# A change to a kernel

A Trainium2 kernel in raw Bass. Each change is traced through the code before it is run; then its result is given, and at the end why.

## The inputs

From the reference program:

~~~python
D_MODEL = 1024
BATCH = 1
SEQ = 256
DEPTH = 2
N_MIXERS = 2
N_A = (DEPTH + 1) // N_MIXERS
N_B = DEPTH // N_MIXERS
S5_WIDTH = D_MODEL
S5_GROUP = 16
S5_GROUPS = S5_WIDTH // S5_GROUP
S5_STATE = 64
S5_CHUNK = 128
S5_DT_MIN = 1e-3
S5_DT_MAX = 1e-1
N_HEADS = 8
HEAD_DIM = D_MODEL // N_HEADS
ATTN_WIDTH = N_HEADS * HEAD_DIM
MOBA_BLOCK = 256
MOBA_TOPK = 3
Q_BLOCK = 128
ROPE_THETA = 500000.0
ROT_DIM = HEAD_DIM // 4
D_FF = 2816
MACARON_WEIGHT = 0.5
EPS = 1e-6
GRID_W = 64
HEAD_DIM_2 = 64
ROPE_THETA_2 = 10000.0
NEG_INF = -1e30
A_HEADS = 8
A_KV_HEADS = 2
B_HEADS = 8
B_BRANCHES = ((128, 1), (512, 4), (2048, 16))
NUM_BUCKETS = 32
REL_MAX_DISTANCE = 1024
C_HEADS = 16
C_Q_RANK = 256
C_KV_RANK = 128
C_NOPE_DIM = 64
C_ROPE_DIM = 32
C_V_DIM = 64
D_FF_2 = 4 * D_MODEL
A_Q_W = A_HEADS * HEAD_DIM_2
A_KV_W = A_KV_HEADS * HEAD_DIM_2
B_W = B_HEADS * HEAD_DIM_2
AB_IN_W = A_Q_W + 2 * A_KV_W + 3 * B_W
AB_OUT_IN = A_Q_W + B_W
C_QK_DIM = C_NOPE_DIM + C_ROPE_DIM
def setup_inputs(seed=0):
    out = dict(first_inputs(seed))
    for name, value in second_inputs(seed + 1).items():
        if name != "x":
            out[name + "_2"] = value
    return out
def setup_inputs(seed=0):
    import zlib
    import numpy as np
    out = dict(_drawn_inputs(seed))
    spreads = {}
    factors = {'ffn_norm': 3.06,
     'mix_norm': 4.856,
     's5_a_re': 8.0,
     'moba_q_norm': 8.0,
     'moba_k_norm': 8.0,
     'norm_mix_g_2': 7.587,
     'norm_mlp_g_2': 2.716,
     'a_q_norm_g_2': 8.0,
     'a_k_norm_g_2': 8.0,
     'rel_bias_2': 3.854,
     'c_q_norm_g_2': 8.0,
     'c_kv_norm_g_2': 8.0,
     'final_norm_g_2': 2.713}
    for name, (base, spread) in spreads.items():
        noise = np.random.default_rng([zlib.crc32(name.encode()), seed]).standard_normal(out[name].shape)
        drawn = base * np.exp(spread * noise) if base else spread * noise
        out[name] = __import__('jax').numpy.asarray(drawn.astype(out[name].dtype))
    for name, factor in factors.items():
        out[name] = (out[name] * factor).astype(out[name].dtype)
    return out
~~~

## The kernel

This version passes the check below. Parts that the changes do not touch are left out, as marked.

~~~python
from contextlib import ExitStack
import numpy as np
import concourse.bass as bass
from concourse import mybir
ALU = mybir.AluOpType
ACT = mybir.ActivationFunctionType
AX = mybir.AxisListType
F32 = mybir.dt.float32
F32R = mybir.dt.float32r
BF16 = mybir.dt.bfloat16
P = 128
T = 256
# ... lines 13 to 28 left out
STAGES = [("ffn0", 3 * FFN_IT), ("s5", 12), ("ffn1", 3 * FFN_IT), ("ffn2", 3 * FFN_IT), ("moba", 16),
          ("ffn3", 3 * FFN_IT), ("ab", 13), ("mlp0", 2 * MLP_IT), ("mla", 9), ("mlp1", 2 * MLP_IT)]
FIRST = {}
# ... lines 32 to 55 left out
def build(nc, wstream, xT, params, tgain, s5b, s5c, causal, onehot, logn, relb, out, scratch,
# ... lines 57 to 64 left out
    def sb(name, shape, dt=F32, where=None):
        size = (2 if dt == BF16 else 4) * int(np.prod(shape[1:]))
        off = at[0] if where is None else where
        if where is None:
# ... lines 69 to 72 left out
    with ctx:
# ... lines 74 to 163 left out
        def at_iter(base, per, i):
            return base if i is None else i * per + base
# ... lines 166 to 207 left out
        for st, rows in TOK.items():
# ... lines 209 to 225 left out
        for hs in HEADS.values():
            for n, hd in enumerate(hs):
                hd["n_bias"] = sum(x["bias"] is not None for x in hs[:n])
# ... lines 229 to 250 left out
        def evacuated(st, c):
            if c["v"]:
                return S(st + "_evac"), sum(x["v"] is not None for x in TOK[st][:c["q"] + 1])
# ... lines 254 to 261 left out
        def _(sp):
            def load(n, i, slot):
                if i is not None or n >= NSLOT:
                    sp.wait_ge(S("wlo_ready"), at_iter(n - NSLOT + 1, NSLOT, i))
                src = wstream[n] if i is None else wstream[bass.ds(i * NSLOT + n, 1)].rearrange("o p c -> (o p) c")
                sp.dma_start(raw[:, slot, :], src).then_inc(S(f"raw_landed{slot}"), 16)
            def load_half(n, half):
                c = slice(half * CH // 2, (half + 1) * CH // 2)
                sp.dma_start(raw[:, n, c], wstream[n][:, c])\
                    .then_inc(S(f"half_landed{n}" if half == 0 else f"raw_landed{n}"), 16)
            def load_x(b):
                t = slice(2 * b, 2 * b + 2)
                sp.dma_start(h[:, t, :], xT.rearrange("(k p) t -> p k t", p=P)[:, t, :]).then_inc(S(f"x_loaded{b}"), 16)
            load_half(0, 0)
            sp.dma_start(par[:, 0:C_SD], params[:, 0:C_SD]).then_inc(S("gains_loaded"), 16)
            load_x(0)
            load_x(1)
            load_half(0, 1)
            load_x(2)
            load_x(3)
            load_half(1, 0)
            load_half(1, 1)
            sp.dma_start(par[:, C_SD:C_END], params[:, C_SD:C_END]).then_inc(S("par_loaded"), 16)
            load(2, None, 2)
            F5 = FIRST["s5"]
            with sp.Fori(0, F5 // NSLOT) as i:
                for n in range(NSLOT):
                    load(NSLOT + n, i, n)
            def one(n):
                load(n, None, n % NSLOT)
            def store_u(q):
                sp.wait_ge(S("s5_u"), q + 1)
                for x in range(2):
                    sp.dma_start(turned_u[x, 2 * q:2 * q + 2].rearrange("j i c e t -> (c e) (j i) t"),
                                 sq[64 * x:64 * x + 64, 2 * q:2 * q + 2, :].rearrange("p j (i t) -> p (j i) t", i=NPH))\
                        .then_inc(S("s5_ustored"), 16)
            def load_u(q):
                sp.wait_ge(S("s5_ustored"), 32 * (q + 1))
                for x in range(2):
                    sp.dma_start(uP[64 * x:64 * x + 64, 2 * q:2 * q + 2, :, :].rearrange("p j e t -> p j (e t)"),
                                 turned_u[x, 2 * q:2 * q + 2].rearrange("j i c e t -> (i c) j (e t)"))\
                        .then_inc(S("s5_uturned"), 16)
            def store_k():
                sp.wait_ge(S("s5_kc"), 2)
                for r in range(4):
                    sp.dma_start(turned_k[:, :, :, r, :].rearrange("g c j n -> (g c) j n"),
                                 us[32 * r:32 * r + 32, :, :].rearrange("p m (j n) -> p (m j) n", n=64))\
                        .then_inc(S("s5_kstored"), 16)
            def load_k():
                sp.wait_ge(S("s5_kstored"), 64)
                sp.wait_ge(S("s5_kcleared"), 1)
                for g in range(2):
                    for l in range(NPH):
                        row = 64 * g + 16 * l
                        sp.dma_start(Kp[row:row + 16, :, 16 * l:64],
                                     turned_k[g].rearrange("c j r n -> c (j r) n")[:, :, 0:64 - 16 * l])\
                            .then_inc(S("s5_kturned"), 16)
            def turn_y(j):
                sp.wait_ge(S("s5_g"), j + 1)
                sp.dma_start(turned_y[j].rearrange("x m c e t -> (x m c) (e t)"), gs[:, j % 2, :])\
                    .then_inc(S("s5_ystored"), 16)
                sp.wait_ge(S("s5_ystored"), 16 * (j + 1))
                for x in range(2):
                    sp.dma_start(sq[64 * x:64 * x + 64, j, :].rearrange("p (m t) -> p m t", m=NPH),
                                 turned_y[j, x].rearrange("m c e t -> (c e) m t")).then_inc(S("s5_yturned"), 16)
            one(F5 + 3)
            one(F5 + 4)
            sp.wait_ge(S("hidden_lo_ready"), FFN_IT)
            sp.dma_start(gs[:, 0, 0:KT * 16], params[:, C_DD:C_ALL]).then_inc(S("dd_loaded"), 16)
# ... lines 331 to 339 stand in the diff
            store_u(2)
            load_u(2)
            one(F5 + 8)
            store_u(3)
            load_u(3)
            one(F5 + 9)
            for j in range(KT):
                turn_y(j)
            one(F5 + 10)
            one(F5 + 11)
            with sp.Fori(F5 // NSLOT + 3, N_CHUNKS // NSLOT - 1) as i:
                for n in range(NSLOT):
                    load(NSLOT + n, i, n)
            sp.wait_ge(S("wlo_ready"), N_CHUNKS - NSLOT + 1)
            sp.dma_start(raw[:, N_CHUNKS % NSLOT, :], wstream[0]).then_inc(S(f"raw_landed{N_CHUNKS % NSLOT}"), 16)
            for pairs in ((0, 2), (2, 3), (3, 4)):
                t = slice(2 * pairs[0], 2 * pairs[1])
                sp.wait_ge(S("out_ready"), pairs[1])
                sp.dma_start(out.rearrange("(k p) t -> p k t", p=P)[:, t, :], h[:, t, :]).then_inc(S("out_stored"), 16)
            sp.wait_ge(S("out_stored"), 48)
        @block.gpsimd
        def _(pool):
            n_chain = [0]
            def chain(ins):
                n_chain[0] += 1
                ins.then_inc(S("pool_chain"), 1)
                pool.wait_ge(S("pool_chain"), n_chain[0])
            def norm_scale(k):
                for b in range(4):
                    pool.wait_ge(S("squared"), 4 * k + b + 1)
                    if b:
                        chain(pool.tensor_tensor(sq[:, 0:2, :], sq[:, 0:2, :], sq[:, 2 * b:2 * b + 2, :], ALU.add))
                    else:
                        chain(pool.tensor_tensor(sq[:, 0, :], sq[:, 0, :], power[:, 2:3].to_broadcast([P, T]), ALU.add))
                pool.tensor_tensor(sq[:, 0, :], sq[:, 0, :], sq[:, 1, :], ALU.add).then_inc(S("ss_summed"), 1)
                if token_major(k):
                    pool.wait_ge(S("ms_copied"), [n for n in range(k + 1) if token_major(n)].index(k) + 1)
                    pool.tensor_tensor(rtok[:, :], rtok[:, :], power[:, 0:1].to_broadcast([P, TT]), ALU.pow)\
                        .then_inc(S("rtok_ready"), 1)
            def token_rows(st):
                rows = [c for c in TOK[st] if c["dst"]]
                def roots(c):
                    b = c["n_dst"] % NROW
                    hn, w, _g = c["norm"]
                    pool.wait_ge(S(st + "_sq"), c["n_norm"] + 1)
                    ms = tred[b][:, :, 0:hn]
                    chain(pool.tensor_scalar(ms, ms, 1.0 / w, EPS, ALU.mult, ALU.add))
                    pool.tensor_tensor(trr[b][:, :, 0:hn], ms,
                                       power[:, 0:1].unsqueeze(2).to_broadcast([P, TT, hn]), ALU.pow)\
                        .then_inc(S(st + "_root"), 1)
                def turn_pairs(c):
                    b = c["n_dst"] % NROW
                    c0, hn, w, table, half = c["rope"]
                    pool.wait_ge(S(st + "_normed"), normed_upto(st, c))
                    cos, sin = rope(table, half)
                    x = tk[b][:, :, c0:c0 + hn * w].rearrange("p t (h d) -> p t h d", h=hn)
                    rope_steps(pool, chain, x, tsq[b][:, :, :].rearrange("p t c -> p (t c)"), cos, sin, half)
                    if c["dup"]:
                        for t in range(TT):
                            chain(pool.tensor_copy(
                                tsq[b][:, t, :].rearrange("p (v e d) -> p v e d", v=2, e=2),
                                tk[b][:, t, 0:128].rearrange("p (v d) -> p v d", v=2).unsqueeze(2)
                                .to_broadcast([P, 2, 2, 64])))
                    if c["dst"][0] == "ckv":
                        chain(pool.memset(krp[:, :, 0:64], 0.0))
                        chain(pool.tensor_copy(krp[:, :, 64:96], tk[b][:, :, 128:160]))
                    pool.nop().then_inc(S(st + "_roped"), 1)
                for n, c in enumerate(rows):
                    follows_norm = n > 0 and rows[n - 1]["norm"]
                    if c["norm"] and not follows_norm:
                        roots(c)
                    if n + 1 < len(rows) and c["norm"] and rows[n + 1]["norm"]:
                        roots(rows[n + 1])
                    if c["rope"]:
                        turn_pairs(c)
# ... lines 415 to 527 left out
        def _(pe):
# ... lines 529 to 538 left out
            def proj(n, i, bank, operand=None, wait_k=None, first_k=0, stop_k=None, after_fp32=False):
                ohi, olo = operand or (xhi, xlo)
                slot = n % NSLOT
                chunk_ready(n, i)
                if after_fp32:
                    settle(bank)
                for m in range(2 if stop_k is None else 1):
                    for k in range(first_k if m == 0 else 0, stop_k or KT):
                        if m == 0 and wait_k:
                            pe.wait_ge(*wait_k(k))
                        w = slice(m * P, (m + 1) * P)
                        last = mm3(half_bank(bank, m), whi_b[slot][:, k, w], wlo_b[slot][:, k, w],
                                   ohi[:, k, :], olo[:, k, :], k == 0, k == KT - 1)
                if stop_k is None:
                    last.then_inc(S("w_used"), 1)
# ... lines 554 to 563 left out
                    if wait_k:
                        pe.wait_ge(*wait_k(k))
                    for m in range(2):
                        w = slice(m * P, (m + 1) * P)
                        last = mm3(half_bank(bank, m), whi_b[slot][:, k, w], wlo_b[slot][:, k, w],
                                   ohi[:, k, :], olo[:, k, :], k == 0 and m == 0, k == KT - 1)
                last.then_inc(S("w_used"), 1)
            def proj_tok(n, bank, W, wait_k=None):
                slot = n % NSLOT
                chunk_ready(n, None)
                order = [(tt, k) for k in range(KT) for tt in range(TT)] if wait_k else \
                    [(tt, k) for tt in range(TT) for k in range(KT)]
                for tt, k in order:
                    if tt == 0 and wait_k:
                        pe.wait_ge(*wait_k(k))
                    t = slice(tt * P, (tt + 1) * P)
                    last = mm3(ps[:, bank, tt * 256:tt * 256 + W], xhi[:, k, t], xlo[:, k, t],
                               whi_b[slot][:, k, 0:W], wlo_b[slot][:, k, 0:W],
                               k == 0 and (tt == 0 or not wait_k), k == KT - 1)
                last.then_inc(S("w_used"), 1)
            def x_wait(k_norm):
                return lambda k: (S("xlo_ready"), KT * k_norm + k + 1)
            def stats(k, tok=False):
                pe.wait_ge(S("ss_summed"), k + 1)
                if k == 0:
                    pe.wait_ge(S("ones_set"), 2)
                if tok:
                    for tt in range(TT):
                        last = mm(ps[:, 7, tt:tt + 1], sq[:, 0, tt * P:(tt + 1) * P], ones[:, 0:1], True, True)
                else:
                    last = mm(ps[:, 7, 0:T], ones[:, :], sq[:, 0, :], True, True)
                last.then_inc(S("ss_done"), 1)
            def down(st, n, i0, i, b, first=False, final=False):
                chunk_ready(n, i)
                slot = n % NSLOT
                per = 2 if st.startswith("ffn") else 3
                pe.wait_ge(S("hidden_lo_ready"), at_iter(BEFORE[st]["hlo"] + i0 + 1, per, i))
                for dt in range(KT):
                    for f in range(2):
                        w = slice(dt * P, (dt + 1) * P)
                        last = mm3(half_bank(dt // 2, dt % 2), whi_d[slot][:, f, w], wlo_d[slot][:, f, w],
                                   hid_hi(b)[:, f, :], hid_lo(b)[:, f, :], first and f == 0 and dt % 2 == 0,
                                   final and f == 1)
                    if final and dt % 2 == 1 and dt < KT - 1:
                        last.then_inc(S("acc_done"), 1)
                last.then_inc(S("w_used"), 1)
            def start_stage(k):
                if k == 0:
                    pe.wait_ge(S("ones_set"), 2)
                else:
                    pe.wait_ge(S("h_ready"), 4 * k)
            def ffn(st):
                F, k = FIRST[st], NORM_OF[st]
                proj_first(F, 4, x_wait(k))
                start_stage(k)
                if F == 0:
                    proj_first(F + 1, 5, None)
                else:
                    proj(F + 1, None, 5)
                stats(k)
                def body(i):
                    for u in range(2):
                        b, n = (1 + u) % 2, F + 2 + 3 * u
# ... lines 627 to 633 stand in the diff
                    body(i)
                down(st, F + 3 * FFN_IT - 1, FFN_IT - 1, None, (FFN_IT - 1) % 2, final=True)
            def mlp(st):
                F, k = FIRST[st], NORM_OF[st]
                proj_first(F, 4, x_wait(k))
                stats(k)
                start_stage(k)
                def body(i):
                    for u in range(3):
                        n = F + 1 + 2 * u
                        proj(n, i, 4 + (1 + u) % 3, after_fp32=u == 0 and i is None)
                        down(st, n + 1, u, i, u, first=u == 0 and i is None)
                body(None)
                with pe.Fori(1, (MLP_IT - 1) // 3) as i:
                    body(i)
                down(st, F + 2 * MLP_IT - 1, MLP_IT - 1, None, (MLP_IT - 1) % 3, final=True)
            def s5():
                F, k = FIRST["s5"], NORM_OF["s5"]
                def turn_B(f):
                    if f >= 4:
                        pe.wait_ge(S("s5_bt"), f - 3)
                    for jj in range(8):
                        for g in range(2):
                            rows = slice(64 * g, 64 * g + 64)
                            last = mm(ps[rows, f % 4, jj * 64:(jj + 1) * 64],
                                      LB[rows, f // 4, 8 * (f % 4) + jj, :, :].rearrange("p b c -> p (b c)"),
                                      ident[rows, rows], True, True)
                    last.then_inc(S("s5_bT"), 1)
                proj_first(F, 4, x_wait(k))
                start_stage(k)
                pe.wait_ge(S("s5_prepared"), 1)
                pe.wait_ge(S("s5_spread"), 4)
                pe.wait_ge(S("par_loaded"), 16)
                for q in range(NP_S5):
                    j, r = q // 4, q % 4
                    for ri in range(2):
                        last = pe.matmul(ps[32 * r:32 * r + 32, 6, 64 * j:64 * j + 64], LBp[:, ri, q, :],
                                         CL[:, ri, q, 0:NPH, :].rearrange("p a b -> p (a b)"),
                                         start=ri == 0, stop=ri == 1, skip_group_check=True)
                last.then_inc(S("s5_kmm"), 1)
                stats(k)
                for f in range(4):
                    turn_B(f)
                proj(F + 1, None, 5)
                for f in range(4, 8):
                    turn_B(f)
                pe.wait_ge(S("s5_kc"), 2)
                proj(F + 2, None, 6)
                def drive(j):
                    if j == 0:
                        pe.wait_ge(S("s5_bt"), 8)
                    if j >= 2:
                        pe.wait_ge(S("s5_t"), j - 1)
                    pe.wait_ge(S("s5_uturned"), 32 * (j // 2 + 1))
                    for r in range(4):
                        for ri in range(2):
                            for g in range(2):
                                rows = slice(64 * g, 64 * g + 64)
                                last = mm(ps[rows, j % 2, ri * T + r * NC:ri * T + (r + 1) * NC],
                                          BT[rows, ri, 4 * j + r, :], uP[rows, j, r, :], True, True)
                    last.then_inc(S("s5_v"), 1)
                def read_out(j):
                    if j == 0:
# ... lines 697 to 735 left out
                proj(F + 3, None, 7)
# ... lines 737 to 746 left out
                proj(F + 7, None, GLU_BANKS[3])
                proj_first(F + 8, OUT_BANKS[0], lambda k: (S("s5_ylo"), k // 2 + 1), operand=(yhi, ylo))
                for q in range(1, 4):
                    proj(F + 8 + q, None, OUT_BANKS[q], operand=(yhi, ylo))
# ... lines 751 to 786 left out
            def attention(st, o_banks):
# ... lines 788 to 828 left out
                else:
                    pe.wait_ge(S(st + "_rowT"), sum(c["dst"] is not None for c in TOK[st]))
                    pe.wait_ge(S(st + "_evac"), sum(c["v"] is not None for c in TOK[st]))
                    if st == "ab":
                        pe.wait_ge(S("bvec_ready"), 1)
                for s in range(n + 3):
# ... lines 835 to 840 left out
                    if s >= n and s < n + 2:
                        k0, k1 = ((0, 4), (4, 6))[s - n]
                        proj(FO, None, o_banks[0], operand=(yhi, ylo), wait_k=head_ready, first_k=k0, stop_k=k1)
                for q in range(4):
                    proj(FO + q, None, o_banks[q], operand=(yhi, ylo), wait_k=head_ready if q == 0 else None,
# ... lines 846 to 926 left out
            ffn("ffn3")
# ... lines 928 to 941 left out
        def _(act):
            def split_hi(n, i=None):
                slot = n % NSLOT
                act.wait_ge(S(f"raw_landed{slot}"), at_iter(16 * (n // NSLOT + 1), 16 * BODY // NSLOT, i))
                if i is not None or n >= NSLOT:
                    act.wait_ge(S("w_used"), at_iter(n - NSLOT + 1, BODY, i))
                act.copy(whi[:, slot, :], raw[:, slot, :]).then_inc(S("whi_ready"), 1)
# ... lines 949 to 964 left out
            def out_projection(st, F):
                for q in range(3):
                    split_hi(F + q + 2)
                x_high(NORM_OF[st] + 1, before_last=lambda: split_hi(F + 5))
# ... lines 969 to 977 left out
            def hidden(st, i0, i, b, per, n_old):
                act.wait_ge(S("hidden_ready"), at_iter(BEFORE[st]["hid"] + i0 + 1, per, i))
                if n_old is not None:
# ... lines 981 to 994 left out
            def ffn(st):
                F = FIRST[st]
                if F:
                    split_hi(F + 2)
                    root(NORM_OF[st])
                    split_hi(F + 3)
# ... lines 1001 to 1003 left out
                split_hi(F + 4)
                hidden(st, 0, None, 0, 2, None)
                if F == 0:
                    first_c()
                def body(i, after=None):
                    for u in range(2):
                        c = F + 2 + 3 * u
                        if u or i is not None:
                            split_hi(c + 2, i)
                        split_hi(c + 3, i)
                        silu(st, 1 + u, i)
                        hidden(st, 1 + u, i, (1 + u) % 2, 2, F + 3 * (1 + u) - 2)
                        split_hi(c + 4, i)
                        if after and u == 0:
                            after()
                body(None)
                last = (FFN_IT - 1) // 2 - 1
                with act.Fori(1, last + (1 if F else 0)) as i:
                    body(i)
                if F == 0:
                    body(last, after=spread)
                split_hi(F + 3 * FFN_IT + 1)
                x_high(NORM_OF[st] + 1, squares_after="all" if st == "ffn1" else "before")
            def mlp(st):
                F = FIRST[st]
                split_hi(F + 2)
                root(NORM_OF[st])
                hidden(st, 0, None, 0, 3, None)
                with act.Fori(0, (MLP_IT - 1) // 3) as i:
                    for u in range(3):
                        c = F + 1 + 2 * u
                        split_hi(c + 2, i)
                        hidden(st, 1 + u, i, (1 + u) % 3, 3, F + 2 * (1 + u) - 4)
                        split_hi(c + 3, i)
                if st != "mlp1":
                    split_hi(F + 2 * MLP_IT + 1)
                    x_high(NORM_OF[st] + 1)
            def s5():
                F, k = FIRST["s5"], NORM_OF["s5"]
                def copy_B(f):
                    act.wait_ge(S("s5_bT"), f + 1)
                    act.copy(BT[:, f // 4, 8 * (f % 4):8 * (f % 4) + 8, :], ps[:, f % 4, :].rearrange("p (a b) -> p a b", a=8))\
                        .then_inc(S("s5_bt"), 1)
                def gelu(j):
                    act.wait_ge(S("s5_y"), j + 1)
                    if j >= 2:
                        act.wait_ge(S("s5_ystored"), 16 * (j - 1))
                    act.activation(gs[:, j % 2, :], ps[:, 4 + j % 2, 0:T], ACT.Gelu_apprx_tanh).then_inc(S("s5_g"), 1)
                def gelu_high(j):
                    act.wait_ge(S("s5_yturned"), 32 * (j + 1))
                    act.copy(xhi[:, j, :], sq[:, j, :]).then_inc(S("s5_ghi"), 1)
                split_hi(F + 2)
                for f in range(4):
                    copy_B(f)
                root(k)
                split_hi(F + 3)
                for f in range(4, 8):
                    copy_B(f)
                split_hi(F + 4)
                split_hi(F + 5)
                split_hi(F + 6)
                for j in range(KT):
                    gelu(j)
                    if j >= 2:
                        gelu_high(j - 2)
# ... lines 1069 to 1080 stand in the diff
            def project_rows(st):
                F, k = FIRST[st], NORM_OF[st]
                waiting = []
                def evacuate(c):
                    q, bank = c["q"], 4 + c["q"] % 3
                    act.wait_ge(S("w_used"), F + q + 1)
                    if q == 0:
                        act.wait_ge(S("rtok_ready"), ("moba", "ab", "mla").index(st) + 1)
                    if c["dst"]:
                        n = c["n_dst"]
                        if n >= NROW:
                            act.wait_ge(S(st + "_rowt"), n - NROW + 1)
                        if c["norm"]:
                            hn, w, _g = c["norm"]
                            for t in range(TT):
                                for hd in range(hn):
                                    last = act.activation(
                                        tsq[n % NROW][:, t, hd * w:(hd + 1) * w],
                                        ps[:, bank, t * 256 + hd * w:t * 256 + (hd + 1) * w], ACT.Square,
                                        scale=rtok[:, t:t + 1], accum_out=tred[n % NROW][:, t, hd:hd + 1])
                            last.then_inc(S(st + "_sq"), 1)
                        for t in range(TT):
                            act.activation(tk[n % NROW][:, t, 0:c["W"]], ps[:, bank, t * 256:t * 256 + c["W"]], ACT.Copy,
                                           scale=rtok[:, t:t + 1]).then_inc(S(st + "_tk"), 1)
                    if c["v"]:
                        c0, w, v0 = c["v"]
                        for t in range(TT):
                            last = act.activation(vtok[:, t, v0:v0 + w], ps[:, bank, t * 256 + c0:t * 256 + c0 + w],
                                                  ACT.Copy, scale=rtok[:, t:t + 1])
                        last.then_inc(S(st + "_evac"), 1)
                def turned(c):
                    n = c["n_dst"]
                    bank = 2 + n % 2
                    kind, i0 = c["dst"]
                    act.wait_ge(S(st + "_rowt"), n + 1)
                    if kind in "qk":
                        dst = (qT if kind == "q" else kT)[:, i0:i0 + 2, :]
                        if c["rev"]:
                            act.copy(dst.rearrange("p m (t c) -> p (m t) c", t=TT), reversed_tiles(bank2(bank)))\
                                .then_inc(S(st + "_rowT"), 1)
                        else:
                            act.copy(dst, bank2(bank)).then_inc(S(st + "_rowT"), 1)
                    elif kind == "cq":
                        act.copy(cqhi[:, :, :], bank2(bank)).then_inc(S("mla_cqhi"), 1)
                    else:
                        act.copy(ckhi[:, :], half_bank(bank, 0)).then_inc(S("mla_ckhi"), 1)
                        act.copy(kT[64:96, 0, :], half_bank(bank, 1)[64:96]).then_inc(S("mla_kr"), 1)
                for q, c in enumerate(TOK[st]):
                    split_hi(F + q + 2)
                    if q == 0:
                        root(k)
                    if st == "mla" and q == 1:
                        turned(waiting.pop(0))
                    evacuate(c)
                    if len(waiting) == NROW or (waiting and not c["dst"]):
                        turned(waiting.pop(0))
                    if c["dst"]:
                        waiting.append(c)
                if st == "mla":
                    split_hi(F + 4)
                for c in waiting:
                    turned(c)
            def attention(st):
                F, hs = FIRST[st], HEADS[st]
                n = len(hs)
                for s in range(n + 3):
# ... lines 1147 to 1165 left out
                    if st == "mla" and s == n - 1:
                        split_hi(F + len(TOK[st]) + 4)
                    if s < n:
# ... lines 1169 to 1172 left out
                        for t in range(TT):
                            w = n_keys(hd, t)
                            if hd["bias"] is None:
# ... lines 1176 to 1181 left out
            def mla_up():
# ... lines 1183 to 1208 left out
                split_hi(F + 3)
# ... lines 1210 to 1238 left out
            split_hi(2)
# ... lines 1240 to 1244 left out
            split_hi(3)
# ... lines 1246 to 1251 left out
            ffn("ffn3")
# ... lines 1253 to 1275 left out
        def _(dve):
# ... lines 1277 to 1281 left out
            def split_lo(n, i=None):
                slot = n % NSLOT
                dve.wait_ge(S("whi_ready"), at_iter(n + 1, BODY, i))
                dve.tensor_tensor(wlo[:, slot, :], raw[:, slot, :], whi[:, slot, :], ALU.subtract)\
                    .then_inc(S("wlo_ready"), 1)
# ... lines 1287 to 1334 left out
            def hidden(st, i0, i, b, per, n_up, ahead_of_low=None):
# ... lines 1336 to 1348 left out
                if ahead_of_low is not None:
                    split_lo(ahead_of_low)
# ... lines 1351 to 1354 left out
            def ffn(st):
                F, k = FIRST[st], NORM_OF[st]
                if F:
                    split_lo(F + 2)
                    inverse_root(k)
                    gate(st, 0, None, 0, F)
                    split_lo(F + 3)
# ... lines 1362 to 1367 left out
                def body(i):
                    for u in range(2):
                        c = F + 2 + 3 * u
                        if u or i is not None:
                            split_lo(c + 2, i)
                        gate(st, 1 + u, i, (1 + u) % 2, c)
                        split_lo(c + 3, i)
                        hidden(st, 1 + u, i, (1 + u) % 2, 2, c + 1)
                        split_lo(c + 4, i)
# ... lines 1377 to 1380 left out
                if st == "ffn1":
                    advance(k + 1, 0.5, range(4), acc_landed(st, n))
                    split_lo(n + 1)
                else:
                    advance(k + 1, 0.5, range(4), acc_landed(st, n), lambda b: split_lo(n + 1) if b == 1 else None)
            def mlp(st):
                F, k = FIRST[st], NORM_OF[st]
                split_lo(F + 2)
                inverse_root(k)
                hidden(st, 0, None, 0, 3, F)
                with dve.Fori(0, (MLP_IT - 1) // 3) as i:
                    for u in range(3):
                        c = F + 1 + 2 * u
                        split_lo(c + 2, i)
                        hidden(st, 1 + u, i, (1 + u) % 3, 3, c)
                        split_lo(c + 3, i)
                n = F + 2 * MLP_IT
                if k + 1 < N_NORMS - 1:
                    advance(k + 1, 1.0, range(4), acc_landed(st, n), lambda b: split_lo(n + 1) if b == 1 else None)
                else:
                    advance_last(k + 1, acc_landed(st, n))
            def out_projection(st, F, banks, phased=False):
                advance(NORM_OF[st] + 1, 1.0, banks, lambda b: (S("w_used"), F + b + 1),
                        before=lambda b: split_lo(F + b + 2), phased=phased)
# ... lines 1405 to 1434 left out
                    chain(TT_(Q["tA"], Q["tA"], Q["tB"], op))
                    chain(TT_(Q[o], Q["tA"], Q["den"], ALU.mult))
                chain(TT_(Q["mag2"], Q["mag"], Q["mag"], ALU.mult))
                chain(TT_(Q["tA"], Q["s"], Q["s"], ALU.mult))
                chain(TS(Q["e2c"], Q["tA"], -2.0, 1.0, ALU.mult, ALU.add))
                chain(TT_(Q["tB"], Q["s"], Q["c"], ALU.mult))
                chain(TS(Q["e2s"], Q["tB"], 2.0, None, ALU.mult))
                chain(TT_(Q["mag2"], Q["mag2"], Q["mag2"], ALU.mult))
                chain(TT_(Q["tA"], Q["e2s"], Q["e2s"], ALU.mult))
                chain(TT_(Q["tB"], Q["e2s"], Q["e2c"], ALU.mult))
                chain(TS(Q["e2c"], Q["tA"], -2.0, 1.0, ALU.mult, ALU.add))
                TS(Q["e2s"], Q["tB"], 2.0, None, ALU.mult).then_inc(S("s5_coefs"), 1)
            def s5():
                F, k = FIRST["s5"], NORM_OF["s5"]
                rstd_p = rstd[:, :].rearrange("p (t i) -> p i t", i=NPH).unsqueeze(1).to_broadcast([P, 2, NPH, NC])
                def scaled(q):
                    dve.wait_ge(S("w_used"), F + q + 1)
                    for m in range(2):
                        dve.tensor_tensor(sq[:, 2 * q + m, :].rearrange("p (i t) -> p i t", i=NPH),
                                          half_bank(4 + q, m).rearrange("p (t i) -> p i t", i=NPH),
                                          rstd_p[:, m], ALU.mult).then_inc(S("s5_u" if m else "s5_u0"), 1)
                def turn_back(j):
                    b = j % 2
                    dve.wait_ge(S("s5_v"), j + 1)
                    if j >= 2:
                        dve.wait_ge(S("s5_scan"), 2 * (j - 1))
                        dve.wait_ge(S("s5_a"), 2 * (j - 1))
                    dve.tensor_tensor(t1[b][:, :, :, :], four(b), turn(Ec, j), ALU.mult)
                    dve.tensor_tensor(t2[b][:, :, :, :], four(b), turn(Es, j), ALU.mult).then_inc(S("s5_t"), 1)
                def scan(j):
                    dve.wait_ge(S("s5_a"), 2 * j + 2)
                    if j == 0:
                        dve.wait_ge(S("s5_m4"), 1)
                    if j >= 2:
                        dve.wait_ge(S("s5_p"), j - 1)
                    m = m4[:, 4 * j:4 * j + 4, :].rearrange("p r c -> p (r c)")
                    for ri in range(2):
                        dve.tensor_tensor_scan(ps[:, 2 + j % 2, ri * T:(ri + 1) * T], m,
                                               t1[j % 2][:, ri, :, :].rearrange("p r c -> p (r c)"), 0.0,
                                               ALU.mult, ALU.add).then_inc(S("s5_scan"), 1)
                def turn_on(j):
                    dve.wait_ge(S("s5_scan"), 2 * j + 2)
                    if j >= 2:
                        dve.wait_ge(S("s5_y"), j - 1)
                        dve.wait_ge(S("s5_h"), 2 * (j - 1))
                    dve.tensor_tensor(p1[j % 2][:, :, :, :], four(2 + j % 2), turn(Ec, j), ALU.mult)
                    dve.tensor_tensor(p2[j % 2][:, :, :, :], four(2 + j % 2), turn(Es, j), ALU.mult).then_inc(S("s5_p"), 1)
                def gelu_low(j):
                    dve.wait_ge(S("s5_ghi"), j + 1)
                    dve.tensor_tensor(xlo[:, j, :], sq[:, j, :], xhi[:, j, :], ALU.subtract).then_inc(S("s5_glo"), 1)
                split_lo(F + 2)
                dve.wait_ge(S("s5_kmm"), 1)
                dve.wait_ge(S("dd_loaded"), 16)
                kc = us[:, :, :].rearrange("p m (j n) -> p (m j) n", n=64)
                kps = ps[:, 6, :].rearrange("p (j n) -> p j n", n=64)
                dd = gs[:, 0, 0:KT * 16].rearrange("p (j n) -> p j n", n=16)
                dve.tensor_tensor(kc[:, :, 0:16], kps[:, :, 0:16], dd, ALU.add).then_inc(S("s5_kc"), 1)
                dve.tensor_copy(kc[:, :, 16:64], kps[:, :, 16:64]).then_inc(S("s5_kc"), 1)
                inverse_root(k)
                scaled(0)
                split_lo(F + 3)
                scaled(1)
                split_lo(F + 4)
                scaled(2)
# ... lines 1499 to 1508 stand in the diff
                    scan(j)
# ... lines 1510 to 1520 stand in the diff
                        dve.wait_ge(S("s5_ylo"), q)
# ... lines 1522 to 1527 stand in the diff
                for q, c in enumerate(TOK[st]):
                    split_lo(F + q + 2)
                    if st == "ab" and q == 0:
                        dve.wait_ge(S("bvec_sum"), 1)
                        dve.wait_ge(S("rb_loaded"), 48)
                        dve.tensor_tensor(bvec[:, :], ps[0:8, 1, :], lgn[:, :], ALU.add).then_inc(S("bvec_ready"), 1)
                    if not c["norm"]:
                        continue
                    if st == "mla" and q == 1:
                        dve.wait_ge(S("mla_cqhi"), 1)
                        dve.tensor_tensor(cqlo[:, :, :], bank2(2), cqhi[:, :, :], ALU.subtract)\
                            .then_inc(S("mla_cqlo"), 1)
                    hn, w, g = c["norm"]
                    b = c["n_dst"] % NROW
                    if c["n_norm"] == 0 and st == "moba":
                        dve.wait_ge(S("tg_loaded"), 16)
                    dve.wait_ge(S(st + "_root"), c["n_norm"] + 1)
                    dve.wait_ge(S(st + "_tk"), 2 * c["n_dst"] + 2)
                    for t in range(TT):
                        for hd in range(hn):
                            x = tk[b][:, t, hd * w:(hd + 1) * w]
                            dve.scalar_tensor_tensor(out=x, in0=x, scalar=trr[b][:, t, hd:hd + 1], in1=tg[:, g:g + w],
                                                     op0=ALU.mult, op1=ALU.mult).then_inc(S(st + "_normed"), 1)
            def attention(st, o_banks):
                F, hs = FIRST[st], HEADS[st]
                n = len(hs)
                for s in range(n + 3):
                    if s < n:
                        b, hd = s % 2, hs[s]
                        dve.wait_ge(S(st + "_sc"), s + 1)
                        if s >= 2:
                            dve.wait_ge(S(st + "_exp"), 2 * (s - 1))
                        src = bank2(b)
                        if hd["bias"] is not None:
                            if hd["n_bias"] == 0:
                                dve.wait_ge(S("mask_loaded" if st == "moba" else "bias_loaded"),
                                            16 if st == "moba" else 128)
                            for t in range(TT):
                                i = hd["bias"]
                                w = n_keys(hd, t)
                                if i == "mask":
                                    add = mask[:, t, 0:w]
                                else:
                                    row_ = biasA[:, i, :] if i < 5 else biasB[:, i - 5, :]
                                    add = row_[:, P - P * t:P - P * t + T]
                                dve.scalar_tensor_tensor(out=lg[b][:, t, 0:w], in0=ps[:, b, t * T:t * T + w],
                                                         scalar=hd["scale"], in1=add, op0=ALU.mult, op1=ALU.add)\
                                    .then_inc(S(st + "_lg"), 1)
                            dve.wait_ge(S(st + "_lg"), 2 * hd["n_bias"] + 2)
                            src = lg[b][:, :, :]
                        if hd["bias"] == "mask":
                            for t in range(TT):
                                chain(dve.reduce_max(mx[b][:, t:t + 1], lg[b][:, t, 0:n_keys(hd, t)], AX.X))
                        else:
                            chain(dve.reduce_max(mx[b][:, :], src, AX.X))
                        dve.tensor_scalar(nmx[b][:, :], mx[b][:, :], -hd["scale"] if hd["bias"] is None else -1.0,
                                          None, ALU.mult).then_inc(S(st + "_nmx"), 1)
                    if st == "mla" and s == n:
                        split_lo(F + len(TOK[st]) + 4)
                    if 0 <= s - 3 < n and hs[s - 3]["row"] + hs[s - 3]["dv"] == P:
                        tile = hs[s - 3]["tile"]
                        dve.wait_ge(S(st + "_ohi"), tile + 1)
                        dve.tensor_tensor(ylo[:, tile, :], ps[:, 4 + tile % 2, 0:T], yhi[:, tile, :], ALU.subtract)\
                            .then_inc(S(st + "_olo"), 1)
                out_projection(st, F + len(TOK[st]) + (3 if st == "mla" else 0), o_banks)
            def mla_up():
                F = FIRST["mla"] + 2
                split_lo(F + 2)
# ... lines 1596 to 1599 left out
                for u in range(4):
# ... lines 1601 to 1604 left out
                    if u == 2:
                        split_lo(F + 3)
# ... lines 1607 to 1629 left out
            split_lo(2)
            s5_angles()
            split_lo(3)
# ... lines 1633 to 1638 left out
            ffn("ffn3")
# ... lines 1640 to 1749 left out
~~~

## The check

Each version is built for the chip and then run in the instruction-level simulator with its race detector on. The run must end, and the outputs must be finite and agree with the reference within bounds. A version can fail by a data race, a semaphore race, a deadlock, NaN or inf, wrong values, a read of memory that it has not written, or a refusal by the build. The simulator fills memory that was never written with NaN and refuses most reads of bytes that still belong to an earlier tile.

## Change 1, to the kernel above

~~~diff
--- before.py
+++ after.py
@@ -331,9 +331,9 @@
             one(F5 + 5)
             store_k()
             store_u(0)
-            load_k()
             load_u(0)
             store_u(1)
+            load_k()
             one(F5 + 6)
             load_u(1)
             one(F5 + 7)
@@ -627,7 +627,7 @@
                         proj(n, i, 4 + 2 * b, after_fp32=u == 0 and i is None)
                         if u == 0 and i is None:
                             pe.wait_ge(S("root_ready"), roots_upto(k))
-                        proj(n + 1, i, 5 + 2 * b)
+                        proj(n + 1, i, 5 + 2 * b, after_fp32=st == "ffn3" and u == 0 and i is None)
                         down(st, n + 2, u, i, u, first=u == 0 and i is None)
                 body(None)
                 with pe.Fori(1, (FFN_IT - 1) // 2) as i:
@@ -1069,12 +1069,14 @@
                 gelu_high(KT - 2)
                 gelu_high(KT - 1)
                 for q in range(4):
-                    if q:
+                    if q in (1, 2):
                         split_hi(F + 4 + q + 2)
                     act.wait_ge(S("w_used"), F + 4 + q + 1)
                     if q:
                         act.wait_ge(S("s5_us"), q)
                     act.activation(gs[:, :, :], bank2(GLU_BANKS[q]), ACT.Sigmoid).then_inc(S("s5_sig"), 1)
+                    if q == 2:
+                        split_hi(F + 9)
                     act.wait_ge(S("s5_us"), q + 1)
                     act.copy(yhi[:, 2 * q:2 * q + 2, :], us[:, :, :]).then_inc(S("s5_yhi"), 1)
                 out_projection("s5", F + 8)
@@ -1499,10 +1501,9 @@
                 split_lo(F + 5)
                 turn_back(0)
                 turn_back(1)
-                scaled(3)
                 scan(0)
                 turn_on(0)
-                split_lo(F + 6)
+                scaled(3)
                 for j in range(1, KT):
                     if j + 1 < KT:
                         turn_back(j + 1)
@@ -1510,11 +1511,12 @@
                     turn_on(j)
                     if j >= 5:
                         gelu_low(j - 5)
+                split_lo(F + 6)
                 for j in range(KT - 5, KT):
                     gelu_low(j)
                 for q in range(4):
                     t = slice(2 * q, 2 * q + 2)
-                    if q:
+                    if q in (1, 2):
                         split_lo(F + 4 + q + 2)
                     dve.wait_ge(S("s5_sig"), q + 1)
                     if q:
@@ -1522,6 +1524,7 @@
                     dve.tensor_tensor(us[:, :, :], sq[:, t, :], gs[:, :, :], ALU.mult).then_inc(S("s5_us"), 1)
                     dve.wait_ge(S("s5_yhi"), q + 1)
                     dve.tensor_tensor(ylo[:, t, :], us[:, :, :], yhi[:, t, :], ALU.subtract).then_inc(S("s5_ylo"), 1)
+                split_lo(F + 9)
                 out_projection("s5", F + 8, OUT_BANKS, phased=True)
             def project_rows(st):
                 F, k = FIRST[st], NORM_OF[st]
~~~

### Trace

1. Hunks in order.
   - SP queue: `load_k()` moves from before `load_u(0)` to after `store_u(1)`. It touches `Kp`, `s5_kstored`, `s5_kcleared`, `s5_kturned`.
   - PE `ffn`: `proj(n + 1, ...)` gains `after_fp32` for ffn3's first trip, so it calls `settle` on bank 5 + 2b.
   - ACT `s5`: `split_hi(F+9)` moves from the head of q=3 to after the Sigmoid of q=2. It touches `whi`, `whi_ready`, `w_used`.
   - DVE: `scaled(3)` moves behind `turn_on(0)`. `split_lo(F+6)` moves from before the j loop to after it. They touch `sq`, bank 7, `s5_u`, `wlo`, `wlo_ready`.
   - DVE: `split_lo(F+9)` moves from the head of q=3 to after the q loop.

2. Constants. The SP prologue loads chunks 0, 1, 2, its Fori starts at `NSLOT + n`, and the straight part resumes at `one(F5 + 3)`. With the loop ending at chunk F5 + NSLOT - 1, NSLOT = 3. F5 follows ffn0's `3 * FFN_IT`; with D_FF = 2816 and 256-wide chunks FFN_IT is 11, so F5 = 33. KT = 1024/128 = 8.

3. Can the moved `load_k()` block SP? The order is now `one(38)`, `store_k`, `store_u(0)`, `load_u(0)`, `store_u(1)`, `load_k`, `one(39)`. `store_u(1)` waits `s5_u` >= 2, which comes from `scaled(1)`. DVE reaches that after `split_lo(36)`. Chunk 36 was loaded by `one(F5 + 3)`, and the bank is filled by `proj(F + 1)`, whose operands do not include `Kp`. `load_k` still waits `s5_kstored` >= 64, after the four DMAs of `store_k`. No printed wait closes a cycle here.

4. PE hunk: `settle` is in left-out lines, so its body stays undecided. The call adds only what `proj(n, ..., after_fp32=...)` three lines above already invokes on its own bank. No printed line shows a fault.

5. ACT hunk: the order stays 40, 41, 42, so `whi_ready` still counts chunks. `split_hi(42)` waits `w_used` >= 40. At q=2 ACT has already waited `w_used` >= F+4+2+1 = 40, so slot 0's former chunk 39 is spent. It also needs raw chunk 42 landed, that is, SP's `one(F5 + 9)`. That load is followed next.

6. `scaled(3)` later: it needs `w_used` >= F+4 = 37, from `proj(F + 3)`, and feeds `store_u(3)`. `drive(j)` waits `s5_uturned` >= 32·(j//2 + 1), so pair 3 is first needed by `drive(6)`. Before `scaled(3)`, DVE waits only for `drive(0)`, `drive(1)` and the work of j = 0. Pair 0 suffices for those. No cycle comes from `scaled(3)` by itself.

7. `split_lo(F+6)` = `split_lo(39)` later: who needs it? SP's `load(n, None, slot)` runs `sp.wait_ge(S("wlo_ready"), n - NSLOT + 1)`. For `one(F5 + 9)`, n = 42, so the wait is `wlo_ready` >= 40. Each `split_lo` adds 1, chunks run in order from 0, so value 40 requires `split_lo(39)`. The earlier `one(F5 + 8)` waits for 39, met by `split_lo(38)`, which still stands before `turn_back(0)`.

   SP's printed order is `one(F5 + 8)`, `store_u(3)`, `load_u(3)`, `one(F5 + 9)`, then `for j in range(KT): turn_y(j)`. Hence no `turn_y` is issued until `split_lo(39)` has finished.

8. Does DVE need a `turn_y` before reaching `split_lo(39)`? The loop by hand:
   - j=1: `turn_back(2)`, `scan(1)`, `turn_on(1)`, no `gelu_low`.
   - j=4: `turn_back(5)`, `scan(4)`, `turn_on(4)`, still none.
   - j=5: `turn_back(6)`, `scan(5)`, `turn_on(5)`, then `if j >= 5: gelu_low(j - 5)`, so `gelu_low(0)`.
   - j=7 would run `gelu_low(2)`, and only afterwards `split_lo(F + 6)`.

   `gelu_low(0)` executes `dve.wait_ge(S("s5_ghi"), 1)`. The increment is ACT's `gelu_high(0)`, which first waits `s5_yturned` >= 32. Those increments are the two last DMAs of SP's `turn_y(0)`, 16 each. SP is held at `one(F5 + 9)` waiting `wlo_ready` >= 40, and DVE supplies the 40th increment only after the loop. The cycle is DVE `gelu_low(0)` → ACT `gelu_high(0)` → SP `turn_y(0)` → SP `one(42)` → DVE `split_lo(39)`.

9. Could another path release it? The only increment of `wlo_ready` for chunk 39 shown is the moved call, and semaphore waits on SP run in its program order. In the old order `split_lo(39)` ran before the j loop, so `one(42)` could pass and `turn_y(0)` followed. The Trainium skill names an unsatisfiable set of semaphore waits as a usual cause of a hang.

10. DVE last hunk: `split_lo(42)` after q=3 keeps chunk order before `out_projection`'s `split_lo(43)`. SP's `one(F5 + 11)` waits `wlo_ready` >= 42, met by `split_lo(41)` at q=2. This hunk closes.

11. Forecast: the cycle of step 8 holds on every schedule, since each link is a counted wait behind in-order issue. DVE should stop at j=5 in `gelu_low(0)`, with SP at chunk 42 and ACT at `gelu_high(0)`. No race or wrong value was found that would be met earlier. A deadlock is expected.

Verdict before the run: it deadlocks (chance of passing: 3 in 100).

### Result

The version deadlocked.

~~~text
DeadlockException: Deadlock detected!
simulate(): machine quiescent with 8 timeline(s) still parked — deadlock:
  Core 0: ACT waits for SP, SP waits for DVE, DVE waits for ACT.
  The program has branches, so an instruction said to be still to come may never run.
  Core 0: ACT is stuck at I-9689 (Activation, kernel.py:1051): s5_ystored (Sem122) is 0 and must be >= 16. SP I-242 (DMACopy, kernel.py:321) would add 16, but comes 1 instruction after I-240, where SP is stuck; 7 more instructions would add to it.
  Core 0: SP is stuck at I-240 (DMACopy, kernel.py:267): wlo_ready (Sem111) is 39 and must be >= 40. DVE I-11415 (TensorTensor, kernel.py:1287) would add 1, but comes 18 instructions after I-11386, where DVE is stuck; 105 more instructions would add to it.
  Core 0: DVE is stuck at I-11386 (TensorTensor, kernel.py:1486): s5_ghi (Sem235) is 0 and must be >= 1. ACT I-9691 (TensorCopy, kernel.py:1054) would add 1, but comes 1 instruction after I-9689, where ACT is stuck; 7 more instructions would add to it.
  Core 0: PE is stuck at I-2578 (EventSemaphore, just before kernel.py:530): s5_g (Sem121) is 2 and must be >= 3. ACT I-9689 (Activation, kernel.py:1051) would add 1, but ACT is stuck at it; 5 more instructions would add to it.
  Core 0: PL is stuck at I-611 (EventSemaphore, just before kernel.py:485): s5_t (Sem137) is 7 and must be >= 8. DVE I-11391 (TensorTensor, kernel.py:1465) would add 1, but comes 3 instructions after I-11386, where DVE is stuck.
~~~

## Trying a fix

Step 8 found this fault: `wlo_ready` at 39 needs 40 at `one(F5 + 9)`, while DVE waits on `s5_ghi`. ACT is parked one link earlier, at `gelu(2)` on `s5_ystored`, also raised by `turn_y(0)`. The repair must run `split_lo(F + 6)` before `gelu_low(0)`.

~~~diff
--- before.py
+++ after.py
@@ -1510,7 +1510,8 @@
                     scan(j)
                     turn_on(j)
+                    if j == 5:
+                        split_lo(F + 6)
                     if j >= 5:
                         gelu_low(j - 5)
-                split_lo(F + 6)
                 for j in range(KT - 5, KT):
                     gelu_low(j)
~~~

The run already carried DVE past `turn_on(5)` and ACT past `split_hi(F + 6)`, so the `whi_ready` wait of the moved call is met. `wlo_ready` reaches 40, SP issues chunk 42 and then `turn_y(0)`. Chunk order is kept. The remaining risk is a fault hidden behind the hang: the late `split_lo(F + 9)`, or the left-out `settle` in ffn3. The printed counts of the first close. Chance of passing: 88 in 100.

The patched version passed the check.

The pass confirms that splitting chunk 39 just before `gelu_low(0)` frees the load. It cures the fault: the call stays after `turn_on(5)`, and gives up only its place behind the rest of the loop. "The repair must run `split_lo(F + 6)` before `gelu_low(0)`" is too strong: by the printed waits, `one(F5 + 9)` could instead follow the `turn_y` loop. The change's other hunks passed together, not each alone; the patched version was not run on a chip.

## Why change 1 failed

The rule that decides the case, that a wait blocks all later work of its queue, comes from the code and the message. Before the change the chunk's split stood ahead of DVE's j loop, so the load's wait did not depend on the turns queued behind it. A chip would hang too: the Trainium skill's page "Debugging Trainium Hangs" names unsatisfiable semaphore waits as a cause. Not run there.

The trace in hindsight. The forecast of a deadlock was right, and steps 7 and 8 decided it.

Step 11 is false in "ACT at `gelu_high(0)`": ACT's order puts `gelu(2)` first, and it parks there. Step 8's path through `gelu_high(0)` is still a true dependency.

Step 4 rested on the left-out `settle`. Step 6 leans on left-out PE and Pool lines for the work of j = 0. The patched version keeps the edits of steps 3 to 6 and 10, which settles those doubts for the check.

To carry over. When an increment, such as that of a `split_lo` which frees a ring slot, is moved later on its engine, find each wait that needs its count and list what stands behind that wait on its queue. Check that the engine needs none of it, directly or through other engines, before the moved call.
